# A change to a kernel

A Trainium2 kernel in raw Bass. Each change is traced through the code before it is run; then its result is given, and at the end why.

## The inputs

From the reference program:

~~~python
D_MODEL = 2048
BATCH = 1
SEQ = 256
DEPTH = 1
D_MIX = 2 * D_MODEL
D_A = D_MIX // 2
CHUNK_A = 128
N_GROUPS_A = 16
D_HEAD_A = D_A // N_GROUPS_A
D_SSM = D_MIX - D_A
SSM_HEAD_DIM = 64
N_SSM_HEADS = D_SSM // SSM_HEAD_DIM
N_SSM_GROUPS = 8
HEADS_PER_GROUP = N_SSM_HEADS // N_SSM_GROUPS
D_STATE = 128
SSM_CONV = 4
SSD_CHUNK = 128
D_XBC = D_SSM + 2 * N_SSM_GROUPS * D_STATE
D_IN = 2 * D_A + D_SSM + D_XBC + N_SSM_HEADS
D_FF = 5632
FFN_CONV = 3
D_PLE = 256
EPS = 1e-6
kernel_name = "hybrid_gmlp_ssd_convffn_ple"
_drawn_inputs = setup_inputs
def setup_inputs(seed: int = 0) -> dict:
    key = jax.random.key(seed)
    ks = jax.random.split(key, 32)
    f32 = jnp.float32
    nrm = lambda k, shape, scale: jax.random.normal(k, shape, f32) * scale
    gain = lambda k, n: 1.0 + 0.05 * jax.random.normal(k, (DEPTH, n), f32)
    dt0 = jnp.exp(jax.random.uniform(ks[5], (DEPTH, N_SSM_HEADS), f32,
                                     np.log(1e-3).astype(np.float32), np.log(1e-1).astype(np.float32)))
    dt_bias = dt0 + jnp.log(-jnp.expm1(-dt0))
    return {
        "x": jax.random.normal(ks[0], (BATCH, SEQ, D_MODEL), f32),
        "p": jax.random.normal(ks[1], (DEPTH, BATCH, SEQ, D_PLE), f32),
        "norm_mix_g": gain(ks[2], D_MODEL),
        "w_in": nrm(ks[3], (DEPTH, D_MODEL, D_IN), D_MODEL ** -0.5),
        "ln_a_g": gain(ks[4], D_A),
        "ln_a_b": nrm(ks[6], (DEPTH, D_A), 0.02),
        "w_s": nrm(ks[7], (DEPTH, N_GROUPS_A, CHUNK_A, CHUNK_A), CHUNK_A ** -0.5),
        "b_s": 1.0 + nrm(ks[8], (DEPTH, N_GROUPS_A, CHUNK_A), 0.1),
        "norm_a_g": gain(ks[9], D_A),
        "conv_ssm_w": nrm(ks[10], (DEPTH, SSM_CONV, D_XBC), SSM_CONV ** -0.5),
        "conv_ssm_b": nrm(ks[11], (DEPTH, D_XBC), 0.02),
        "dt_bias": dt_bias,
        "a_log": jnp.log(jax.random.uniform(ks[12], (DEPTH, N_SSM_HEADS), f32, 1.0, 16.0)),
        "d_skip": 1.0 + nrm(ks[13], (DEPTH, N_SSM_HEADS), 0.1),
        "ssm_norm_g": gain(ks[14], D_SSM),
        "w_out": nrm(ks[15], (DEPTH, D_MIX, D_MODEL), D_MIX ** -0.5),
        "norm_ffn_g": gain(ks[16], D_MODEL),
        "w_up": nrm(ks[17], (DEPTH, D_MODEL, 2 * D_FF), D_MODEL ** -0.5),
        "conv_ffn_w": nrm(ks[18], (DEPTH, FFN_CONV, 2 * D_FF), FFN_CONV ** -0.5),
        "conv_ffn_b": nrm(ks[19], (DEPTH, 2 * D_FF), 0.02),
        "w_down": nrm(ks[20], (DEPTH, D_FF, D_MODEL), D_FF ** -0.5),
        "norm_ple_g": gain(ks[21], D_MODEL),
        "w_ple_gate": nrm(ks[22], (DEPTH, D_MODEL, D_MODEL), D_MODEL ** -0.5),
        "w_ple": nrm(ks[23], (DEPTH, D_PLE, D_MODEL), D_PLE ** -0.5),
        "norm_final_g": 1.0 + 0.05 * jax.random.normal(ks[24], (D_MODEL,), f32),
    }
def setup_inputs(seed=0):
    import zlib
    import numpy as np
    out = dict(_drawn_inputs(seed))
    spreads = {}
    factors = {'ln_a_g': 4.049,
     'ln_a_b': 22.097,
     'conv_ssm_b': 4.062,
     'conv_ffn_b': 5.389,
     'norm_ple_g': 8.0}
    for name, (base, spread) in spreads.items():
        noise = np.random.default_rng([zlib.crc32(name.encode()), seed]).standard_normal(out[name].shape)
        drawn = base * np.exp(spread * noise) if base else spread * noise
        out[name] = __import__('jax').numpy.asarray(drawn.astype(out[name].dtype))
    for name, factor in factors.items():
        out[name] = (out[name] * factor).astype(out[name].dtype)
    return out
~~~

## The kernel

This version passes the check below. Parts that the changes do not touch are left out, as marked.

~~~python
from contextlib import ExitStack
import concourse.bass as bass
from concourse import mybir
F32 = mybir.dt.float32
F32R = mybir.dt.float32r
ALU = mybir.AluOpType
ACT = mybir.ActivationFunctionType
AX = mybir.AxisListType
P = 128
SEQ = 256
NT = SEQ // P
D = 2048
KD = D // P
NB = 512
NBLK = D // NB
BT = NB // P
# ... lines 17 to 20 left out
HEADS = GROUPS * HPG
D_FF = 5632
KF = D_FF // P
FB = D_FF // NB
D_PLE = 256
# ... lines 26 to 31 stand in the diff
G0 = Z0 + NBLK
V0 = G0 + GROUPS
O0 = V0 + 2 * NBLK
F0 = O0 + 2 * NBLK
CHUNK_D = (F0 + 2 * FB) * CB
# ... lines 37 to 42 stand in the diff
C_MIX, C_FFN, C_PLE, C_A, C_SSM, C_BS = 0, 16, 32, 48, 64, 80
C_CONV = 96
C_CONVF = C_CONV + GROUPS * BT * 5
N_PRM = C_CONVF + 2 * KF * 4
class Order:
    def __init__(self, sem):
        self.sem, self.n, self.i, self.per = sem, 0, 0, 0
    def mark(self, instruction):
        instruction.then_inc(self.sem, 1)
        self.n += 1
    def wait(self, engine):
        engine.wait_ge(self.sem, self.per * self.i + self.n)
    def enter(self, i, per, first=0):
        self.i, self.per, self.first, self.start = i, per, first, self.n
# ... lines 57 to 61 left out
def build(nc, x, xT, wstream, wdt, prm_d, rows_d, wsT_d, ln_d, pT_d, gf_d, out):
    ctx = ExitStack()
    with ctx:
        def sb(stack, name, shape, dt=F32):
            return stack.enter_context(nc.sbuf_tensor(name, shape, dt))
        def sem(name):
            return ctx.enter_context(nc.semaphore(name))
        h = sb(ctx, "h", [P, NT * D])
        h3 = h[:, :].rearrange("p (t d) -> p t d", t=NT)
        aH = sb(ctx, "aH", [P, KD, SEQ], F32R)
        aL = sb(ctx, "aL", [P, KD, SEQ], F32R)
        raw = sb(ctx, "raw", [P, SLOTS, KC, NB])
        wH = sb(ctx, "wH", [P, SLOTS, KC, NB], F32R)
        wL = sb(ctx, "wL", [P, SLOTS, KC, NB], F32R)
        prm = sb(ctx, "prm", [P, N_PRM])
        ident = sb(ctx, "ident", [P, P])
        ones = sb(ctx, "ones", [P, P])
        rb = sb(ctx, "rb", [P, SEQ])
        dg = sb(ctx, "dg", [P, NT, P])
# ... lines 81 to 89 left out
        half, eps, inv_d, inv_g = (cols(8) for _ in range(4))
# ... lines 91 to 93 left out
        ssP, sP, rP = cols(8, NT, NBLK), cols(2), cols(2)
        ssF, sF, rF = cols(8, NT, NBLK), cols(2), cols(2)
# ... lines 96 to 111 left out
        rows = sb(mix, "rows", [P, 3, HEADS])
# ... lines 113 to 118 left out
        xTs = sb(start, "xTs", [P, KD, SEQ])
        wdtr = sb(start, "wdtr", [P, KD, HEADS])
# ... lines 121 to 149 left out
        junk = cfG[:, :, :].rearrange("p (t a) c -> p t (a c)", t=NT)
        praw = xf[:, 0:KC, 2:2 + SEQ]
        ffn.close()
        last = ExitStack()
        pw = sb(last, "pw", [P, NT, D])
        gate = sb(last, "gate", [P, NT, NB])
        gf = sb(last, "gf", [P, D])
        last.close()
        ps = [ctx.enter_context(nc.psum_tensor(f"ps{n}", [P, NB], F32)) for n in range(8)]
        def tok_bank(block, t):
            return ps[2 * (block % 2) + t]
# ... lines 161 to 169 stand in the diff
        wdth_ready, wdtl_ready, dtmm_done, csmm_done = (
            sem(n) for n in ("wdth_ready", "wdtl_ready", "dtmm_done", "csmm_done"))
        wpad_ready, dtt_ready, dtu_ready, dte_ready, adt_ready, ea_ready = (
            sem(n) for n in ("wpad_ready", "dtt_ready", "dtu_ready", "dte_ready", "adt_ready", "ea_ready"))
        dttr_done = sem("dttr_done")
        cv0_ready, conv_ready, silu_ready = sem("cv0_ready"), sem("conv_ready"), sem("silu_ready")
        ua_ready, diff_done, exp_ready = sem("ua_ready"), sem("diff_done"), sem("exp_ready")
        xtr_done, scores_done, tok_ready = sem("xtr_done"), sem("scores_done"), sem("tok_ready")
        btok_ready, ct_ready = sem("btok_ready"), sem("ct_ready")
        xd_ready, yx_ready, st_done, st_ready = sem("xd_ready"), sem("yx_ready"), sem("st_done"), sem("st_ready")
        m_ready, y_done, y_ready = sem("m_ready"), sem("y_done"), sem("y_ready")
        ssg_ready, rg_ready, yn_ready = sem("ssg_ready"), sem("rg_ready"), sem("yn_ready")
        ytr_done, yh_ready, yl_ready = sem("ytr_done"), sem("yh_ready"), sem("yl_ready")
        ws_in, ws_ready, mv_ready, rs_ready, vn_ready = (
            sem(n) for n in ("ws_in", "ws_ready", "mv_ready", "rs_ready", "vn_ready"))
        sg_done, ya_ready, ssa_ready, yatr_done, yah_ready, yal_ready = (
            sem(n) for n in ("sg_done", "ya_ready", "ssa_ready", "yatr_done", "yah_ready", "yal_ready"))
        sa_ready, ra_ready = sem("sa_ready"), sem("ra_ready")
        hcopy_done, ssh_ready, htr_done, fh_ready, fl_ready = (
            sem(n) for n in ("hcopy_done", "ssh_ready", "htr_done", "fh_ready", "fl_ready"))
        sh_ready, rh_ready = sem("sh_ready"), sem("rh_ready")
        pads_ready, fpads_ready = sem("pads_ready"), sem("fpads_ready")
        fc0_ready, fconv_ready, fsilu_ready, gu_ready, guh_ready, gul_ready = (
# ... lines 193 to 200 stand in the diff
        by_gpsimd = (yx_ready, hcopy_done)
        act_order, dve_order, pool_order = Order(sem("act_order")), Order(sem("dve_order")), Order(sem("pool_order"))
# ... lines 203 to 219 stand in the diff
                pool.sem_inc(first, 1)
            tt = pool.tensor_tensor
            order = pool_order
            def rsqrt(dst, src, inverse, done):
                order.mark(tt(dst, src, inverse[:, 0:NT], ALU.mult))
                order.wait(pool)
                order.mark(tt(dst, dst, eps[:, 0:NT], ALU.add))
                order.wait(pool)
                tt(dst, dst, half[:, 0:NT], ALU.pow).then_inc(done, 1)
            pool.memset(eps, EPS).then_inc(const_ready, 1)
            pool.memset(inv_d, 1.0 / D).then_inc(const_ready, 1)
            pool.memset(inv_g, 1.0 / GC).then_inc(const_ready, 1)
            pool.memset(half, -0.5).then_inc(const_ready, 1)
            pool.memset(ones[:, :], 1.0).then_inc(const_ready, 1)
            pool.memset(ident[:, :], 0.0).then_inc(const_ready, 1)
            pool.wait_ge(const_ready, 6)
            pool.affine_select(out=ident[:, :], in_=ident[:, :], compare_op=ALU.not_equal, fill=1.0, base=0,
                               pattern=[[-1, P]], channel_multiplier=1).then_inc(const_ready, 1)
            pool.affine_select(out=upper[:, :], in_=ones[:, :], compare_op=ALU.is_ge, fill=0.0, base=0,
                               pattern=[[1, P]], channel_multiplier=-1).then_inc(masks_ready, 1)
            pool.affine_select(out=lower[:, :], in_=ones[:, :], compare_op=ALU.is_ge, fill=0.0, base=-1,
                               pattern=[[-1, P]], channel_multiplier=1).then_inc(masks_ready, 1)
            pool.wait_ge(masks_ready, 2)
            pool.tensor_copy(lowerR[:, :], lower[:, :]).then_inc(masks_ready, 1)
            for part in (wdtH, wdtL):
                pool.memset(part[:, :, HEADS:P].bitcast(F32), 0.0).then_inc(wpad_ready, 1)
            pool.wait_ge(ss0_ready, 1)
# ... lines 247 to 252 stand in the diff
            pool.memset(xs[:, :, 0:3], 0.0).then_inc(pads_ready, 1)
            pool.wait_ge(adt_ready, 2)
            pool.wait_ge(ea_ready, 1)
            def ln_factors(i):
                pool.wait_ge(ws_in, i * 32 + 32)
                pool.wait_ge(mv_ready, i + 1)
                order.mark(tt(rs, mv[:, :, 1], eps, ALU.add))
                order.wait(pool)
                tt(rs, rs, half, ALU.pow).then_inc(rs_ready, 1)
                pool.wait_ge(rs_ready, i * 2 + 1)
                tt(nm, mv[:, :, 0], rs, ALU.mult).then_inc(rs_ready, 1)
                pool.affine_select(out=wsT, in_=wsT, compare_op=ALU.is_ge, fill=0.0, base=0,
                                   pattern=[[0, BT], [1, P]], channel_multiplier=-1).then_inc(ws_ready, 1)
            def window(g, one, two):
                if two:
# ... lines 268 to 276 left out
                    order.wait(pool)
# ... lines 278 to 313 left out
            with pool.Fori(0, NBLK) as n:
                pool.wait_ge(dve_evac, n * 2 + (V_O + 2) + 1)
                pool.tensor_copy(h3[:, :, bass.ds(n * NB, NB)], hb).then_inc(hcopy_done, 1)
# ... lines 317 to 320 left out
            for t in range(NT):
                pool.tensor_scalar(dg[:, t, :], ident[:, :], rH[:, t:t + 1], None, ALU.mult).then_inc(dg_ready, 1)
            with pool.Fori(0, NBLK // 2) as i:
                pool.wait_ge(dve_evac, i * 2 + (V_D + 1) + 1)
                pool.tensor_copy(h3[:, :, bass.ds(i * 2 * NB, NB)], hb).then_inc(hcopy_done, 1)
# ... lines 326 to 332 stand in the diff
                act.sem_inc(first, 1)
            fn = act.activation
            order = act_order
            def split(r, j):
                act.wait_ge(raw_in[j], r * 16 + 16)
                act.wait_ge(chunk_used, r * SLOTS + (j + 1 - SLOTS))
                fn(wH[:, j, :, :], raw[:, j, :, :], ACT.Copy).then_inc(wh_ready, 1)
            def splits(lo, hi):
                while lo < hi:
                    if lo % SLOTS == 0 and hi - lo >= 2 * SLOTS:
                        with act.Fori(lo // SLOTS, hi // SLOTS) as r:
                            for j in range(SLOTS):
                                split(r, j)
                        lo = hi // SLOTS * SLOTS
                    else:
                        split(lo // SLOTS, lo % SLOTS)
                        lo += 1
            def evac_high(dst, banks, k0, col):
                for m in range(BT):
                    ins = fn(dst[:, bass.ds(k0 + m, 1), :].rearrange("p a c -> p (a c)"),
# ... lines 353 to 368 stand in the diff
                    if k < 2 * SLOTS:
                        act.wait_ge(raw_in[j], 16)
# ... lines 371 to 386 stand in the diff
                act.wait_ge(chunk_used, (b + 1) * CB)
                for t in range(NT):
                    ins = fn(z4[:, 2 * b:2 * b + 2, t, :], tok_bank(b, t)[:, :].rearrange("p (g c) -> p g c", g=2),
                             ACT.Silu, scale=r0[:, t:t + 1])
                ins.then_inc(act_evac, 1)
# ... lines 392 to 395 left out
                fn(dtT[0:HEADS, :], ps[4][0:HEADS, 0:SEQ], ACT.Copy).then_inc(dtt_ready, 1)
                act.wait_ge(rbmm_done, 1)
                fn(rb[:, :], ps[6][:, 0:SEQ], ACT.Copy).then_inc(rb_ready, 1)
# ... lines 399 to 401 left out
                act.wait_ge(rows_in, 16)
                order.wait(act)
                fn(dte, dte, ACT.Exp, scale=-1.0).then_inc(dte_ready, 1)
                fn(rows[:, 1, :], rows[:, 1, :], ACT.Exp).then_inc(dte_ready, 1)
# ... lines 406 to 408 left out
                fn(ed[:, :], ps[7][:, P:P + HEADS], ACT.Exp).then_inc(ea_ready, 1)
# ... lines 410 to 426 left out
            def y_evac(g):
                act.wait_ge(ytr_done, g)
                for m in range(2):
                    ins = fn(yBH[:, bass.ds(g * 2 + (m - 2), 1), :].rearrange("p a c -> p (a c)"),
                             ps[5][:, m * SEQ:(m + 1) * SEQ], ACT.Copy,
                             scale=prm[:, bass.ds(g * 2 + (C_SSM + m - 2), 1)])
                ins.then_inc(yh_ready, 1)
            def window(g, s, two):
# ... lines 435 to 440 left out
                for m in range(BT):
                    w = C_CONV + 5 * m
                    ins = fn(cv[:, m, :], xs[:, m, 3:3 + SEQ], ACT.Identity,
                             scale=prm[:, bass.ds(g * (5 * BT) + (w + 3), 1)],
# ... lines 445 to 473 left out
            def v_window(i, s, ssd):
                act.wait_ge(chunk_used, i * (2 * CB) + (V0 + 1) * CB)
                act.wait_ge(sg_done, i + 1)
                act.dma_start(wsT, wsT_d[i]).then_inc(ws_in, 16)
                act.dma_start(lnr, ln_d[i].partition_broadcast(P)).then_inc(ws_in, 16)
                if ssd:
                    xtok_evac(GROUPS)
                for t in range(NT):
                    ins = fn(v[:, t, :], tok_bank(0, t)[:, :], ACT.Gelu_apprx_tanh, scale=r0[:, t:t + 1])
                ins.then_inc(act_evac, 1)
                s(0, 2)
                if ssd:
                    state_evac(GROUPS)
                s(2, 5)
                if ssd:
                    gated_norm(GROUPS)
                s(5, 7)
# ... lines 491 to 497 stand in the diff
                ins.then_inc(act_evac, 1)
                s(CB, CB + 3)
                act.wait_ge(ya_ready, i + 1)
# ... lines 501 to 506 stand in the diff
                s(CB + 5, 2 * CB)
            def vu_splits(i):
                def s(lo, hi):
                    for c in range(lo, hi):
# ... lines 511 to 522 stand in the diff
                        split(n * 4 + (3 + 2 * O0 + c // 4), c % 4)
                s(0, CB + 1)
                act.wait_ge(dve_evac, n * 2 + (V_O + 2) + 1)
                for t in range(NT):
                    ins = fn(junk[:, t, :], hb[:, t, :], ACT.Square, accum_out=ssH[:, t, bass.ds(n, 1)])
                ins.then_inc(ssh_ready, 1)
                s(CB + 1, CB + 3)
                act.wait_ge(htr_done, n + 1)
                evac_high(aH, 4, n * BT, C_FFN).then_inc(fh_ready, 1)
                s(CB + 3, 2 * CB)
            act.wait_ge(rbmm_done, 2)
            fn(rb[:, :], ps[6][:, 0:SEQ], ACT.Copy).then_inc(rb_ready, 1)
            act.wait_ge(hcopy_done, NBLK + 1)
            with act.Fori(0, FB) as i:
                for b, cf in enumerate((cfG, cfU)):
                    def s(lo, hi):
                        for c in range(lo, hi):
                            split(i * 4 + (3 + 2 * F0 + 2 * b + c // 4), c % 4)
# ... lines 541 to 543 left out
                    for m in range(BT):
                        w = C_CONVF + 4 * (m + b * KF)
                        ins = fn(cf[:, m, :], xf[:, m, 2:2 + SEQ], ACT.Identity,
                                 scale=prm[:, bass.ds(i * (4 * BT) + (w + 2), 1)],
# ... lines 548 to 566 left out
            for n in range(NBLK):
# ... lines 568 to 574 left out
                if n % 2 == 0:
                    splits(q + 1, q + 6)
                    act.wait_ge(htr_done, NBLK + 1 + n // 2)
                    evac_high(aH, 4, n * BT, C_PLE).then_inc(fh_ready, 1)
# ... lines 579 to 582 left out
            for n in range(NBLK):
                act.wait_ge(chunk_used, CHUNK_P + n + 1)
                for t in range(NT):
                    ins = fn(pw[:, t, n * NB:(n + 1) * NB], tok_bank(n, t)[:, :], ACT.Copy)
                ins.then_inc(act_evac, 1)
                if n == 0:
                    act.dma_start(gf[:, :], gf_d.partition_broadcast(P)).then_inc(gf_in, 16)
                if n == 1:
                    act.wait_ge(htr_done, NBLK + 3)
                    evac_high(aH, 4, 1 * BT, C_PLE).then_inc(fh_ready, 1)
                if n < NBLK - 1:
                    splits(q, q + 1)
                    q += 1
            act.wait_ge(htr_done, NBLK + 4)
            evac_high(aH, 4, 3 * BT, C_PLE).then_inc(fh_ready, 1)
# ... lines 598 to 604 stand in the diff
                    ins = fn(gate[:, t, :], tok_bank(n, t)[:, :], ACT.Sigmoid, scale=rP[:, t:t + 1])
                ins.then_inc(act_evac, 1)
                act.wait_ge(hf_ready, n + 1)
                for t in range(NT):
                    ins = fn(junk[:, t, :], h3[:, t, n * NB:(n + 1) * NB], ACT.Square, accum_out=ssF[:, t, n:n + 1])
                ins.then_inc(ssf_ready, 1)
# ... lines 611 to 616 stand in the diff
                dve.sem_inc(first, 1)
            tt, stt, ts = dve.tensor_tensor, dve.scalar_tensor_tensor, dve.tensor_scalar
            order = dve_order
            def split(r, j):
                dve.wait_ge(wh_ready, r * SLOTS + (j + 1))
                tt(wL[:, j, :, :], raw[:, j, :, :], wH[:, j, :, :].bitcast(F32), ALU.subtract).then_inc(wl_ready, 1)
            def splits(lo, hi):
                while lo < hi:
                    if lo % SLOTS == 0 and hi - lo >= 2 * SLOTS:
                        with dve.Fori(lo // SLOTS, hi // SLOTS) as r:
                            for j in range(SLOTS):
                                split(r, j)
                        lo = hi // SLOTS * SLOTS
                    else:
                        split(lo // SLOTS, lo % SLOTS)
                        lo += 1
            def evac_low(dst, high, banks, k0, col):
                for m in range(BT):
                    ins = stt(dst[:, bass.ds(k0 + m, 1), :].rearrange("p a c -> p (a c)"),
                              ps[banks + m // 2][:, (m % 2) * SEQ:(m % 2 + 1) * SEQ],
                              prm[:, bass.ds(k0 + (col + m), 1)],
# ... lines 638 to 656 stand in the diff
            dve.wait_ge(r0_ready, 1)
            dve.wait_ge(rows_in, 16)
            for t in range(NT):
                ins = stt(dtu[:, t * HEADS:(t + 1) * HEADS], ps[5][:, t * HEADS:(t + 1) * HEADS], r0[:, t:t + 1], rows[:, 0, :],
                          ALU.mult, ALU.add)
# ... lines 662 to 665 left out
            order.wait(dve)
            order.mark(dve.reciprocal(dtq, dtq))
            order.wait(dve)
            order.mark(tt(dte, dte, dtq, ALU.mult))
            order.wait(dve)
            order.mark(tt(dtq, dte, dte, ALU.mult))
            order.wait(dve)
            terms = 8
            order.mark(ts(acc, dtq, 1.0 / (2 * terms + 1), None, ALU.mult))
            for n in range(terms - 1, 0, -1):
                order.wait(dve)
                order.mark(stt(acc, acc, 1.0 / (2 * n + 1), dtq, ALU.add, ALU.mult))
            order.wait(dve)
            order.mark(stt(acc, acc, 1.0, dte, ALU.add, ALU.mult))
            order.mark(ts(dtu, dtu, 0.0, None, ALU.max))
            order.wait(dve)
# ... lines 682 to 707 left out
            def output(g):
# ... lines 709 to 719 left out
                tt(y[:, :, :], y[:, :, :], z4[:, bass.ds(g - 1, 1), :, :].rearrange("p g t c -> p (g t) c"),
                   ALU.mult).then_inc(y_ready, 1)
# ... lines 722 to 729 left out
            def window(g, b, s, two):
                dve.wait_ge(chunk_used, g * CB + (G0 + 1) * CB)
# ... lines 732 to 739 left out
                for tap in (2, 1, 0):
                    for m in range(BT):
                        ins = stt(cv[:, m, :], xs[:, m, tap:tap + SEQ],
                                  prm[:, bass.ds(g * (5 * BT) + (C_CONV + 5 * m + tap), 1)], cv[:, m, :],
                                  ALU.mult, ALU.add)
                    if tap:
                        order.mark(ins)
# ... lines 747 to 754 stand in the diff
                    s(c)
                if two:
                    y_evac(g)
                s(6)
                s(7)
            window(0, 0, lambda c: split(3 + 2 * G0 + c // 4, c % 4), False)
# ... lines 761 to 766 left out
            def v_window(i, s, ssd):
                if ssd:
                    products_evac(GROUPS)
                s(0, 1)
                dve.wait_ge(act_evac, i * 2 + (A_VU + 1))
                for t in range(NT):
                    for gg in range(BT):
                        ins = dve.bn_stats(bst[:, t * BT + gg, :], v[:, t, gg * P:(gg + 1) * P])
                order.mark(ins)
                order.wait(dve)
                s(1, 2)
                for n in range(NT * BT):
                    ins = dve.bn_aggr(mv[:, n, :], bst[:, n, :])
                ins.then_inc(mv_ready, 1)
                s(2, 3)
                dve.wait_ge(rs_ready, i * 2 + 2)
                for t in range(NT):
                    for gg in range(BT):
                        n = t * BT + gg
                        ins = ts(v[:, t, gg * P:(gg + 1) * P], v[:, t, gg * P:(gg + 1) * P],
                                 rs[:, n:n + 1], nm[:, n:n + 1], ALU.mult, ALU.subtract)
                order.mark(ins)
                s(3, 4)
                if ssd:
                    output(GROUPS)
                dve.wait_ge(ws_in, i * 32 + 32)
                order.wait(dve)
                order.mark(tt(v, v, lnr[:, 0, :].unsqueeze(1).broadcast_to([P, NT, NB]), ALU.mult))
                order.wait(dve)
                tt(v, v, lnr[:, 1, :].unsqueeze(1).broadcast_to([P, NT, NB]), ALU.add).then_inc(vn_ready, 1)
                s(4, 7)
                if ssd:
                    y_evac(GROUPS)
                s(7, CB)
            def u_window(i, s):
                s(CB, CB + 1)
                dve.wait_ge(act_evac, i * 2 + (A_VU + 2))
                dve.wait_ge(sg_done, i + 2)
                for t in range(NT):
                    for gg in range(BT):
                        ins = stt(u[:, t, gg * P:(gg + 1) * P], ps[4 + t][:, gg * P:(gg + 1) * P],
                                  prm[:, bass.ds(i * BT + (C_BS + gg), 1)], u[:, t, gg * P:(gg + 1) * P],
                                  ALU.add, ALU.mult)
                ins.then_inc(ya_ready, 1)
                s(CB + 1, CB + 6)
                dve.wait_ge(yah_ready, i + 1)
                evac_low(yAL, yAH, 6, i * BT, C_A).then_inc(yal_ready, 1)
                s(CB + 6, 2 * CB)
            def vu_splits(i):
                def s(lo, hi):
                    for c in range(lo, hi):
                        split(i * 4 + (3 + 2 * V0 + c // 4), c % 4)
                return s
            v_window(0, vu_splits(0), True)
            u_window(0, vu_splits(0))
            with dve.Fori(1, NBLK) as i:
                order.enter(i, 3, 1)
                v_window(i, vu_splits(i), False)
                u_window(i, vu_splits(i))
# ... lines 826 to 834 stand in the diff
                dve.wait_ge(chunk_used, n * (2 * CB) + (O0 + 1) * CB)
                dve.wait_ge(hcopy_done, n + 1)
                dve.wait_ge(ssh_ready, n + 1)
                for t in range(NT):
                    ins = tt(hb[:, t, :], tok_bank(0, t)[:, :], h3[:, t, bass.ds(n * NB, NB)], ALU.add)
                ins.then_inc(dve_evac, 1)
                s(0, CB)
                dve.wait_ge(chunk_used, n * (2 * CB) + (O0 + 2) * CB)
                for t in range(NT):
                    ins = stt(hb[:, t, :], tok_bank(1, t)[:, :], rA[:, t:t + 1], hb[:, t, :], ALU.mult, ALU.add)
                ins.then_inc(dve_evac, 1)
                s(CB, CB + 4)
# ... lines 847 to 852 stand in the diff
            dve.wait_ge(fpads_ready, 1)
            with dve.Fori(0, FB) as i:
                order.enter(i, 2)
                for b, cf in enumerate((cfG, cfU)):
                    def s(lo, hi):
                        for c in range(lo, hi):
                            split(i * 4 + (3 + 2 * F0 + 2 * b + c // 4), c % 4)
                    dve.wait_ge(chunk_used, i * (2 * CB) + (F0 + 1 + b) * CB)
# ... lines 861 to 866 left out
                    for tap in (1, 0):
# ... lines 868 to 871 left out
                        if tap:
                            order.mark(ins)
                            s(2, 3)
                            order.wait(dve)
# ... lines 876 to 895 left out
            for n in range(NBLK):
                q = CHUNK_D + (n + 1) * CF + SLOTS
                dve.wait_ge(chunk_used, CHUNK_D + (n + 1) * CF)
# ... lines 899 to 904 left out
                if n % 2 == 0:
                    splits(q + 1, q + 7)
                    dve.wait_ge(fh_ready, NBLK + 1 + n // 2)
                    evac_low(aL, aH, 4, n * BT, C_PLE).then_inc(fl_ready, 1)
# ... lines 909 to 913 left out
            dve.reduce_sum(sP, ssP, AX.X).then_inc(sp_ready, 1)
            for n in range(1, NBLK):
                splits(q, q + 1)
                q += 1
                if n == 1:
                    dve.wait_ge(fh_ready, NBLK + 3)
                    evac_low(aL, aH, 4, 1 * BT, C_PLE).then_inc(fl_ready, 1)
            dve.wait_ge(fh_ready, NBLK + 4)
# ... lines 922 to 928 stand in the diff
                order.wait(dve)
                tt(h3[:, :, blk], h3[:, :, blk], gate[:, :, :], ALU.add).then_inc(hf_ready, 1)
# ... lines 931 to 955 stand in the diff
                for kk in range(KC):
                    for m in range(BT):
                        out_m = ps[2 * (blk % 2) + m // 2][:, (m % 2) * SEQ:(m % 2 + 1) * SEQ]
                        for n, (w, a) in enumerate(((wH, aH), (wH, aL), (wL, aH))):
                            ins = mm(out_m, w[:, slot, kk, m * P:(m + 1) * P], a[:, k0 + kk, :],
                                     start=first and kk == 0 and n == 0 and m % 2 == 0,
                                     stop=last and kk == KC - 1 and n == 2, skip_group_check=True)
                ins.then_inc(chunk_used, 1)
# ... lines 964 to 981 left out
            def ssd_scores(g):
# ... lines 983 to 990 left out
                for c in range(NT):
                    chunk = slice(c * P, (c + 1) * P)
                    ins = mm(ps[5][:, (c + 1) * P:(c + 2) * P], cv[:, 2, chunk], cv[:, 3, chunk], start=True, stop=True)
                ins.then_inc(scores_done, 1)
            def ssd_states(g):
                pe.wait_ge(btok_ready, g + 1)
                pe.wait_ge(xd_ready, g + 1)
                mm(ps[4][:, 0:GC], btok[:, :], xdd[:, :], start=True, stop=True).then_inc(st_done, 1)
            def ssd_outputs(g):
# ... lines 1000 to 1006 left out
                mm(ps[7][:, 0:GC], ct[:, :], stT[:, :], start=True, stop=True).then_inc(y_done, 1)
            def ssd_transposes(g):
                pe.wait_ge(yn_ready, g + 1)
                for m in range(2):
                    for t in range(NT):
# ... lines 1012 to 1017 stand in the diff
                for c in range(CB):
                    if b == 0:
                        pe.wait_ge(al_ready, 2 * c + 2)
                    tok_chunk(b * CB + c, c % SLOTS, aH, aL, KC * c, b, c == 0, c == CB - 1)
            pe.wait_ge(wdtl_ready, 1)
# ... lines 1023 to 1029 left out
            pe.wait_ge(act_evac, A_Z + 3)
# ... lines 1031 to 1136 left out
            with pe.Fori(0, NBLK // 2) as i:
                for b in range(2):
                    pe.wait_ge(dve_evac, i * 2 + (V_D - 1 + b) + 1)
                    for c in range(CF):
                        if KC * c % BT == 0:
                            pe.wait_ge(gul_ready, KC * c // BT + 1 + 1)
# ... lines 1143 to 1148 left out
            def late_transposes(n, before):
                pe.wait_ge(dve_evac, V_D + n + 1 + 1)
                pe.wait_ge(fl_ready, before + 1)
                transposes(h3[:, :, n * NB:(n + 1) * NB], 4).then_inc(htr_done, 1)
            pe.wait_ge(pl_ready, 1)
            for n in range(NBLK):
                pe.wait_ge(dve_evac, V_D + NBLK - 1 + min(n, 1) + 1)
                if n >= 2:
                    pe.wait_ge(act_evac, A_P + n - 1)
                q = CHUNK_P + n
                tok_chunk(q, q % SLOTS, pH, pL, 0, n, True, True)
                if n == 0:
                    late_transposes(1, NBLK + 2)
            late_transposes(3, NBLK + 3)
            def e_block(q, n, first):
# ... lines 1164 to 1170 stand in the diff
                e_block(CHUNK_E + n * CB, n, n == 0)
def blocks_of(np, w, chunk_rows):
    k, n = w.shape
    w = w.reshape(k // chunk_rows, KC, P, n // NB, NB)
    return w.transpose(3, 0, 2, 1, 4).reshape(n // NB, k // chunk_rows, P, KC * NB)
def kernel(**inputs):
# ... lines 1177 to 1203 left out
    prm = np.concatenate([
# ... lines 1205 to 1226 left out
~~~

## The check

Each version is built for the chip and then run in the instruction-level simulator with its race detector on. The run must end, and the outputs must be finite and agree with the reference within bounds. A version can fail by a data race, a semaphore race, a deadlock, NaN or inf, wrong values, a read of memory that it has not written, or a refusal by the build. The simulator fills memory that was never written with NaN and refuses most reads of bytes that still belong to an earlier tile. The race detector takes semaphore waits and drains, with what follows from them, as order. Queue order serves between TensorE's matmuls and transposes, except in the row-tile case below; on another engine it does not order a compute instruction's write after an earlier compute instruction's read, whatever the distance. It also counts as data races, when nothing orders them, two engines on one PSUM bank and 32-partition quadrant, reads included; two matmuls from different row tiles of one tiling mode into one bank and quadrant; and two Pool instructions in which different Q7 cores both read or both write the same 16 partitions, the cores being counted from each operand's start partition. A wait on an engine's compute instruction covers its earlier compute instructions. Most reads of SBUF or PSUM bytes last written under another tensor's name are refused, padding included.

## Change 1, to the kernel above

~~~diff
--- before.py
+++ after.py
@@ -26,6 +26,7 @@
 EPS = 1e-6
 KC = 2
 SLOTS = 4
+XT_CUTS = (0, 2, 4, 8, 12)
 CB = KD // KC
 CF = KF // KC
 Z0 = 0
@@ -37,6 +38,7 @@
 CHUNK_P = CHUNK_D + NBLK * CF
 CHUNK_E = CHUNK_P + NBLK
 CHUNKS = CHUNK_E + NBLK * CB
+WARM = 16
 AHEAD = 12
 A_Z, A_VU, A_P, A_E = 0, 4, 12, 16
 V_G, V_O, V_F, V_D = 0, 8, 16, 38
@@ -161,9 +163,11 @@
         raw_in = [sem(f"raw_in{j}") for j in range(SLOTS)]
         wh_ready, wl_ready, chunk_used = sem("wh_ready"), sem("wl_ready"), sem("chunk_used")
         act_evac, dve_evac = sem("act_evac"), sem("dve_evac")
-        xT_in = [sem(f"xT_in{j}") for j in range(4)]
-        prm_in, rows_in, x_in, wdt_in, x2_in = (sem(n) for n in ("prm_in", "rows_in", "x_in", "wdt_in", "x2_in"))
-        const_ready, masks_ready = sem("const_ready"), sem("masks_ready")
+        xT_in = [sem(f"xT_in{j}") for j in range(len(XT_CUTS))]
+        gain_in, prm_in, rows_in, wdt_in = (sem(n) for n in ("gain_in", "prm_in", "rows_in", "wdt_in"))
+        x_in = [sem(f"x_in{t}") for t in range(NT)]
+        x2_in = [sem(f"x2_in{pair}") for pair in range(2)]
+        const_ready, masks_ready, warm_ready = sem("const_ready"), sem("masks_ready"), sem("warm_ready")
         ah_ready, al_ready = sem("ah_ready"), sem("al_ready")
         ss0_ready, r0_ready, dg_ready, rbmm_done, rb_ready = (
             sem(n) for n in ("ss0_ready", "r0_ready", "dg_ready", "rbmm_done", "rb_ready"))
@@ -193,8 +197,9 @@
             sem(n) for n in ("fc0_ready", "fconv_ready", "fsilu_ready", "gu_ready", "guh_ready", "gul_ready"))
         p_in, ph_ready, pl_ready, gf_in = sem("p_in"), sem("ph_ready"), sem("pl_ready"), sem("gf_in")
         ssp_ready, sp_ready, rp_ready = sem("ssp_ready"), sem("sp_ready"), sem("rp_ready")
-        hf_ready, ssf_ready, sf_ready, rf_ready, out_ready, stored = (
-            sem(n) for n in ("hf_ready", "ssf_ready", "sf_ready", "rf_ready", "out_ready", "stored"))
+        e0_done, hf_ready, hg_ready, ssf_ready, sf_ready, rf_ready, out0_ready, out1_ready, stored = (
+            sem(n) for n in ("e0_done", "hf_ready", "hg_ready", "ssf_ready", "sf_ready", "rf_ready", "out0_ready",
+                             "out1_ready", "stored"))
         by_tensor = (y_done, sg_done, diff_done)
         by_vector = (y_ready, yl_ready, gul_ready, yal_ready, fl_ready, dve_evac)
         by_scalar = (st_ready, ssh_ready)
@@ -203,17 +208,30 @@
         block = ctx.enter_context(nc.Block())
         @block.sync
         def _(sp):
+            sp.dma_start(prm[:, 0:C_CONV], prm_d[:, 0:C_CONV]).then_inc(gain_in, 16)
+            for j, (k0, k1) in enumerate(zip(XT_CUTS, XT_CUTS[1:] + (KD,))):
+                sp.dma_start(xTs[:, k0:k1, :], xT[:, k0:k1, :]).then_inc(xT_in[j], 16)
+                if j < SLOTS:
+                    sp.dma_start(raw[:, j, :, :], wstream[j]).then_inc(raw_in[j], 16)
+            sp.dma_start(wdtr[:, :, :], wdt).then_inc(wdt_in, 16)
+            def refill(r, j):
+                sp.wait_ge(wl_ready, r * SLOTS + (j + 1 - SLOTS))
+                sp.dma_start(raw[:, j, :, :], wstream[r * SLOTS + j]).then_inc(raw_in[j], 16)
             for j in range(SLOTS):
-                sp.dma_start(raw[:, j, :, :], wstream[j]).then_inc(raw_in[j], 16)
-            sp.dma_start(wdtr[:, :, :], wdt).then_inc(wdt_in, 16)
-            with sp.Fori(1, CHUNKS // SLOTS) as r:
+                refill(1, j)
+                t, half = j // 2, slice(j % 2 * D // 2, (j % 2 + 1) * D // 2)
+                sp.dma_start(h3[:, t, half], x[t * P:(t + 1) * P, half]).then_inc(x_in[t], 16)
+            sp.dma_start(rows[:, :, :], rows_d.partition_broadcast(P)).then_inc(rows_in, 16)
+            sp.dma_start(prm[:, C_CONV:N_PRM], prm_d[:, C_CONV:N_PRM]).then_inc(prm_in, 16)
+            with sp.Fori(2, CHUNKS // SLOTS) as r:
                 for j in range(SLOTS):
-                    sp.wait_ge(wl_ready, r * SLOTS + (j + 1 - SLOTS))
-                    sp.dma_start(raw[:, j, :, :], wstream[r * SLOTS + j]).then_inc(raw_in[j], 16)
-            for t in range(NT):
-                sp.wait_ge(out_ready, t + 1)
-                sp.dma_start(out[t * P:(t + 1) * P, :], h3[:, t, :]).then_inc(stored, 16)
-            sp.wait_ge(stored, 16 * NT)
+                    refill(r, j)
+            for half in range(2):
+                blk = slice(half * D // 2, (half + 1) * D // 2)
+                for t, final in enumerate((out0_ready, out1_ready)):
+                    sp.wait_ge(final, half + 1)
+                    sp.dma_start(out[t * P:(t + 1) * P, blk], pw[:, t, blk]).then_inc(stored, 16)
+            sp.wait_ge(stored, 16 * 2 * NT)
         @block.gpsimd
         def _(pool):
             for first in by_gpsimd:
@@ -247,6 +265,7 @@
             rsqrt(r0, ss0, inv_d, r0_ready)
             pool.wait_ge(r0_ready, 1)
             pool.wait_ge(const_ready, 7)
+            pool.wait_ge(warm_ready, 1)
             for t in range(NT):
                 pool.tensor_scalar(dg[:, t, :], ident[:, :], r0[:, t:t + 1], None, ALU.mult).then_inc(dg_ready, 1)
             pool.wait_ge(dttr_done, 1)
@@ -326,7 +345,7 @@
             pool.wait_ge(sp_ready, 1)
             rsqrt(rP, sP, inv_d, rp_ready)
             pool.wait_ge(sf_ready, 1)
-            rsqrt(rF, sF, inv_d, rf_ready)
+            tt(rF, sF, half[:, 0:NT], ALU.pow).then_inc(rf_ready, 1)
         @block.scalar
         def _(act):
             for first in by_scalar:
@@ -353,16 +372,12 @@
                              ps[banks + m // 2][:, (m % 2) * SEQ:(m % 2 + 1) * SEQ], ACT.Copy,
                              scale=prm[:, bass.ds(k0 + (col + m), 1)])
                 return ins
-            for j in range(4):
-                act.dma_start(xTs[:, 4 * j:4 * j + 4, :], xT[:, 4 * j:4 * j + 4, :]).then_inc(xT_in[j], 16)
-                if j == 0:
-                    act.dma_start(prm[:, :], prm_d).then_inc(prm_in, 16)
-            act.dma_start(h3, x.rearrange("(t p) d -> p t d", p=P)).then_inc(x_in, 16)
-            act.dma_start(rows[:, :, :], rows_d.partition_broadcast(P)).then_inc(rows_in, 16)
-            act.wait_ge(prm_in, 16)
+            act.wait_ge(const_ready, 5)
+            fn(dg[:, 0, 0:1], ones[:, 0:1], ACT.Copy).then_inc(warm_ready, 1)
+            act.wait_ge(gain_in, 16)
             for k in range(KD):
-                if k % 4 == 0:
-                    act.wait_ge(xT_in[k // 4], 16)
+                if k in XT_CUTS:
+                    act.wait_ge(xT_in[XT_CUTS.index(k)], 16)
                 fn(aH[:, k, :], xTs[:, k, :], ACT.Copy, scale=prm[:, C_MIX + k:C_MIX + k + 1]).then_inc(ah_ready, 1)
                 if k % 2 == 1:
                     j = k // 2 % SLOTS
@@ -371,16 +386,17 @@
                         fn(wH[:, j, :, :], raw[:, j, :, :], ACT.Copy).then_inc(wh_ready, 1)
                     else:
                         split(1, j)
-            act.wait_ge(x_in, 16)
             act.wait_ge(al_ready, KD)
             for t in range(NT):
+                split(2, 2 * t)
+                split(2, 2 * t + 1)
+                act.wait_ge(x_in[t], 32)
                 ins = fn(xTs[:, t * 8:t * 8 + 8, :].rearrange("p a b -> p (a b)"), h3[:, t, :], ACT.Square,
                          accum_out=ss0[:, t:t + 1])
             ins.then_inc(ss0_ready, 1)
             act.wait_ge(wdt_in, 16)
             fn(wdtH[:, :, 0:HEADS], wdtr[:, :, :], ACT.Copy).then_inc(wdth_ready, 1)
-            for j in range(SLOTS):
-                split(2, j)
+            act.wait_ge(prm_in, 16)
             act.wait_ge(r0_ready, 1)
             for b in range(NBLK):
                 q0 = AHEAD + b * CB
@@ -491,7 +507,11 @@
                 if ssd:
                     y_evac(GROUPS)
                 s(7, CB)
-            def u_window(i, s):
+            def load_residual(n):
+                act.dma_start(h3[:, :, n * NB:(n + 1) * NB],
+                              x.rearrange("(t p) d -> p t d", p=P)[:, :, n * NB:(n + 1) * NB])\
+                    .then_inc(x2_in[n // 2], 16)
+            def u_window(i, s, last):
                 act.wait_ge(chunk_used, i * (2 * CB) + (V0 + 2) * CB)
                 for t in range(NT):
                     ins = fn(u[:, t, :], tok_bank(1, t)[:, :], ACT.Gelu_apprx_tanh, scale=r0[:, t:t + 1])
@@ -501,6 +521,10 @@
                 for t in range(NT):
                     ins = fn(v[:, t, :], u[:, t, :], ACT.Square, accum_out=ssA[:, t, bass.ds(i, 1)])
                 ins.then_inc(ssa_ready, 1)
+                if last:
+                    act.wait_ge(ssa_ready, NBLK)
+                    load_residual(0)
+                    load_residual(1)
                 s(CB + 3, CB + 5)
                 act.wait_ge(yatr_done, i + 1)
                 evac_high(yAH, 6, i * BT, C_A).then_inc(yah_ready, 1)
@@ -511,12 +535,14 @@
                         split(i * 4 + (3 + 2 * V0 + c // 4), c % 4)
                 return s
             v_window(0, vu_splits(0), True)
-            u_window(0, vu_splits(0))
-            with act.Fori(1, NBLK) as i:
+            u_window(0, vu_splits(0), False)
+            with act.Fori(1, NBLK - 1) as i:
                 v_window(i, vu_splits(i), False)
-                u_window(i, vu_splits(i))
-            act.wait_ge(ssa_ready, NBLK)
-            act.dma_start(h3, x.rearrange("(t p) d -> p t d", p=P)).then_inc(x2_in, 16)
+                u_window(i, vu_splits(i), False)
+            v_window(NBLK - 1, vu_splits(NBLK - 1), False)
+            u_window(NBLK - 1, vu_splits(NBLK - 1), True)
+            load_residual(2)
+            load_residual(3)
             with act.Fori(0, NBLK) as n:
                 def s(lo, hi):
                     for c in range(lo, hi):
@@ -598,7 +624,7 @@
             splits(q, q + CB)
             q += CB
             act.wait_ge(rp_ready, 1)
-            for n in range(NBLK):
+            for n in range(NBLK - 1):
                 act.wait_ge(chunk_used, CHUNK_E + (n + 1) * CB)
                 act.wait_ge(hf_ready, n)
                 for t in range(NT):
@@ -611,6 +637,22 @@
                 hi = min(q + CB, CHUNKS)
                 splits(q, hi)
                 q = hi
+            act.wait_ge(hf_ready, NBLK - 1)
+            for t in range(NT):
+                if t == 0:
+                    act.wait_ge(e0_done, 1)
+                else:
+                    act.wait_ge(chunk_used, CHUNKS)
+                fn(gate[:, t, :], tok_bank(NBLK - 1, t)[:, :], ACT.Sigmoid, scale=rP[:, t:t + 1]).then_inc(act_evac, 1)
+            for t in range(NT):
+                act.wait_ge(hf_ready, NBLK + t)
+                fn(junk[:, t, :], h3[:, t, D - NB:D], ACT.Square, accum_out=ssF[:, t, NBLK - 1:NBLK])\
+                    .then_inc(ssf_ready, 1)
+            act.wait_ge(hg_ready, 1)
+            act.wait_ge(rf_ready, 1)
+            for half in range(2):
+                blk = slice(half * D // 2, (half + 1) * D // 2)
+                fn(pw[:, 1, blk], pw[:, 1, blk], ACT.Copy, scale=rF[:, 1:2]).then_inc(out1_ready, 1)
         @block.vector
         def _(dve):
             for first in by_vector:
@@ -638,19 +680,21 @@
                               high[:, bass.ds(k0 + m, 1), :].rearrange("p a c -> p (a c)").bitcast(F32),
                               ALU.mult, ALU.subtract)
                 return ins
-            dve.wait_ge(prm_in, 16)
+            dve.wait_ge(gain_in, 16)
             for k in range(KD):
-                if k % 4 == 0:
-                    dve.wait_ge(xT_in[k // 4], 16)
+                if k in XT_CUTS:
+                    dve.wait_ge(xT_in[XT_CUTS.index(k)], 16)
                 dve.wait_ge(ah_ready, k + 1)
                 stt(aL[:, k, :], xTs[:, k, :], prm[:, C_MIX + k:C_MIX + k + 1], aH[:, k, :].bitcast(F32),
                     ALU.mult, ALU.subtract).then_inc(al_ready, 1)
                 if k % 2 == 1:
                     split(k // 2 // SLOTS, k // 2 % SLOTS)
+            splits(2 * SLOTS, AHEAD)
+            dve.wait_ge(prm_in, 16)
             dve.wait_ge(wdth_ready, 1)
             tt(wdtL[:, :, 0:HEADS], wdtr[:, :, :], wdtH[:, :, 0:HEADS].bitcast(F32),
                ALU.subtract).then_inc(wdtl_ready, 1)
-            splits(2 * SLOTS, AHEAD + (NBLK - 1) * CB)
+            splits(AHEAD, AHEAD + (NBLK - 1) * CB)
             q = AHEAD + (NBLK - 1) * CB
             splits(q, q + 2)
             dve.wait_ge(dttr_done, 1)
@@ -747,8 +791,11 @@
                         order.wait(dve)
                     else:
                         ins.then_inc(conv_ready, 1)
-                for c in range(1, 3):
-                    s(c)
+                    if tap == 1 and not two:
+                        s(1)
+                if two:
+                    s(1)
+                s(2)
                 if two:
                     output(g)
                 for c in range(3, 6):
@@ -826,9 +873,8 @@
             order.leave(NBLK - 1)
             dve.wait_ge(ssa_ready, NBLK)
             dve.reduce_sum(sA, ssA, AX.X).then_inc(sa_ready, 1)
-            dve.wait_ge(x2_in, 16)
             dve.wait_ge(ra_ready, 1)
-            with dve.Fori(0, NBLK) as n:
+            def o_window(n):
                 def s(lo, hi):
                     for c in range(lo, hi):
                         split(n * 4 + (3 + 2 * O0 + c // 4), c % 4)
@@ -847,6 +893,11 @@
                 dve.wait_ge(fh_ready, n + 1)
                 evac_low(aL, aH, 4, n * BT, C_FFN).then_inc(fl_ready, 1)
                 s(CB + 4, 2 * CB)
+            dve.wait_ge(x2_in[0], 32)
+            o_window(0)
+            dve.wait_ge(x2_in[1], 32)
+            with dve.Fori(1, NBLK) as n:
+                o_window(n)
             dve.wait_ge(ssh_ready, NBLK + 1)
             dve.reduce_sum(sH, ssH, AX.X).then_inc(sh_ready, 1)
             dve.wait_ge(rb_ready, 2)
@@ -922,7 +973,8 @@
             evac_low(aL, aH, 4, 3 * BT, C_PLE).then_inc(fl_ready, 1)
             splits(q, q + CB)
             q += CB
-            for n in range(NBLK):
+            dve.wait_ge(gf_in, 16)
+            for n in range(NBLK - 1):
                 blk = slice(n * NB, (n + 1) * NB)
                 dve.wait_ge(act_evac, A_E + n + 1)
                 order.mark(tt(gate[:, :, :], gate[:, :, :], pw[:, :, blk], ALU.mult))
@@ -931,25 +983,41 @@
                 hi = min(q + CB, CHUNKS)
                 splits(q, hi)
                 q = hi
-            dve.wait_ge(ssf_ready, NBLK)
-            dve.reduce_sum(sF, ssF, AX.X).then_inc(sf_ready, 1)
-            dve.wait_ge(gf_in, 16)
+                dve.wait_ge(hf_ready, n + 1)
+                tt(pw[:, :, blk], h3[:, :, blk], gf[:, blk].unsqueeze(1).broadcast_to([P, NT, NB]), ALU.mult)
+            blk = slice(D - NB, D)
+            for t in range(NT):
+                dve.wait_ge(act_evac, A_E + NBLK + t)
+                order.mark(tt(gate[:, t, :], gate[:, t, :], pw[:, t, blk], ALU.mult))
+                order.wait(dve)
+                tt(h3[:, t, blk], h3[:, t, blk], gate[:, t, :], ALU.add).then_inc(hf_ready, 1)
+            dve.wait_ge(hf_ready, NBLK + 1)
+            tt(pw[:, :, blk], h3[:, :, blk], gf[:, blk].unsqueeze(1).broadcast_to([P, NT, NB]),
+               ALU.mult).then_inc(hg_ready, 1)
+            dve.wait_ge(ssf_ready, NBLK + 1)
+            order.mark(dve.reduce_sum(sF, ssF, AX.X))
+            order.wait(dve)
+            ts(sF, sF, 1.0 / D, EPS, ALU.mult, ALU.add).then_inc(sf_ready, 1)
+            dve.wait_ge(hg_ready, 1)
             dve.wait_ge(rf_ready, 1)
-            for t in range(NT):
-                stt(h3[:, t, :], h3[:, t, :], rF[:, t:t + 1], gf[:, :], ALU.mult, ALU.mult).then_inc(out_ready, 1)
+            for half in range(2):
+                blk = slice(half * D // 2, (half + 1) * D // 2)
+                ts(pw[:, 0, blk], pw[:, 0, blk], rF[:, 0:1], None, ALU.mult).then_inc(out0_ready, 1)
         @block.tensor
         def _(pe):
             for first in by_tensor:
                 pe.sem_inc(first, 1)
             mm = pe.matmul
-            def tok_chunk(chunk, slot, high, low, k0, blk, first, last):
+            def tok_chunk(chunk, slot, high, low, k0, blk, first, last, tile_done=None):
                 pe.wait_ge(wl_ready, chunk + 1)
-                for kk in range(KC):
-                    for t in range(NT):
-                        tok = slice(t * P, (t + 1) * P)
+                for t in range(NT):
+                    tok = slice(t * P, (t + 1) * P)
+                    for kk in range(KC):
                         for n, (a, w) in enumerate(((high, wH), (high, wL), (low, wH))):
                             ins = mm(tok_bank(blk, t)[:, :], a[:, k0 + kk, tok], w[:, slot, kk, :],
                                      start=first and kk == 0 and n == 0, stop=last and kk == KC - 1 and n == 2)
+                    if t == 0 and tile_done is not None:
+                        ins.then_inc(tile_done, 1)
                 ins.then_inc(chunk_used, 1)
             def ch_chunk(chunk, slot, k0, blk, first, last):
                 pe.wait_ge(wl_ready, chunk + 1)
@@ -1012,6 +1080,9 @@
                         ins = pe.transpose(ps[5][:, m * SEQ + t * P:m * SEQ + (t + 1) * P], y[:, t, m * P:(m + 1) * P],
                                            ident[:, :])
                 ins.then_inc(ytr_done, 1)
+            pe.wait_ge(const_ready, 7)
+            for _ in range(WARM):
+                mm(ps[7][:, 0:P], ones[:, :], ident[:, :], start=True, stop=True)
             for b in range(NBLK):
                 if b >= 2:
                     pe.wait_ge(act_evac, A_Z + b - 1)
@@ -1164,7 +1235,8 @@
                 for c in range(CB):
                     if first and c == 6:
                         pe.wait_ge(fl_ready, NBLK + 4 + 1)
-                    tok_chunk(q + c, c % SLOTS, aH, aL, KC * c, n, c == 0, c == CB - 1)
+                    tok_chunk(q + c, c % SLOTS, aH, aL, KC * c, n, c == 0, c == CB - 1,
+                              e0_done if n == NBLK - 1 and c == CB - 1 else None)
             pe.wait_ge(fl_ready, NBLK + 3 + 1)
             for n in range(NBLK):
                 pe.wait_ge(act_evac, A_P + 3 + n)
~~~

### Trace

1. Hunks in order.
   - `XT_CUTS` and `WARM` are constants.
   - Semaphores: `xT_in` becomes 5, `x_in` 2, `x2_in` 2. New ones are `gain_in`, `warm_ready`, `e0_done`, `hg_ready`, `out0_ready`, `out1_ready`.
   - The SP queue takes over the start loads, peels `refill(1, j)`, and stores `pw` instead of `h3`.
   - Pool waits `warm_ready` before `dg`, and `rF` becomes one pow.
   - ACT gets a warm Copy into `dg`, new start waits, and `split(2, ·)` moved before the squares.
   - ACT `load_residual` in four blocks, and the last v/u window peeled.
   - ACT tail per token tile, with a final scale of `pw[:, 1]`.
   - DVE start waits, `splits(8, 12)` moved, `s(1)` moved in `window`, `o_window(0)` peeled, and a new tail on `pw`.
   - PE `tok_chunk` loops swapped, with `tile_done`; 16 warm matmuls into `ps[7]`; `e0_done`.

2. SP start. Are all first chunks and cuts loaded? The zip gives (0,2), (2,4), (4,8), (8,12), (12,16), five DMAs for five semaphores, with `raw` slots 0..3 in between. `refill(1, j)` waits `wl_ready >= j+1`. DVE reaches that after `gain_in`, `xT_in` and `raw_in[j]`, all issued earlier on the queue. Could the x loads behind it stall? At j=3 the wait is `wl_ready >= 4`, made by DVE at k=7, which needs nothing from x. Closed.

3. Shared counts. `x_in[t]` gets two DMAs and is waited only at 32; `x2_in[pair]` likewise; `stored` gets four and is waited at 64. The Trainium skill's DMA page warns that an intermediate value of a shared semaphore names no bytes; only full totals are used here. Closed.

4. Gains. `prm[:, 0:96]` arrives with `gain_in`. The start reads columns 0..15 only. Columns from 96 are read by the conv code, and both ACT and DVE pass `wait_ge(prm_in, 16)` before their later phases. Closed.

5. ACT start. `wait_ge(const_ready, 5)`: the Pool memsets run eps, inv_d, inv_g, half, ones, so the fifth is `ones`, and a wait covers earlier ones. The write to `dg[:, 0, 0:1]` precedes Pool's overwrite through `warm_ready`. `if k in XT_CUTS` at k=0,2,4,8,12 matches the cuts.

6. Can `split(2, j)` before the squares deadlock? It waits `raw_in[j] >= 48` and `chunk_used >= j+5`. At j=3 this is 8: PE chunks 0..7 need `al_ready` 16 and `wl_ready` 8, both made in the k loop. `refill(2, 3)` waits `wl_ready >= 8`. DVE's `splits(8, 12)` has length 4, under 2*SLOTS, so it unrolls, then `splits(12, 36)` is Fori(3, 9). Each chunk is split once. DVE waits `prm_in` only after chunk 11, and that DMA has no later dependency. The squares overwrite `xTs` after `al_ready >= 16`. Closed.

7. PE warm-up. `ones` and `ident` are F32, complete at `const_ready` 7, and Pool gives all seven before waiting `ss0_ready`. `ps[7][:, 0:P]` is written by PE alone with start and stop; its later readers follow later PE writes. No reader exists yet, so there is no bank conflict.

8. `tok_chunk`. For t=0 then t=1, kk 0..1, three products each. The start falls on the first product of each bank, the stop on the last, and the per-bank order is unchanged. `tile_done` goes on the sixth matmul of t=0, `chunk_used` on the last of t=1, so no instruction gets two increments.

9. DVE `s(1)`. With `two` true the order is 1, 2 as before. With `two` false, `s(1)` is emitted in the tap 1 pass and then 2, so each index appears once. Could it wait on an ACT split that itself waits for `conv_ready`? For g=0 it is chunk 45, which needs ACT's split with `chunk_used >= 42`. The ACT and PE window lines around it are left out, so the order there cannot be shown. No printed line makes ACT's chunk 45 split depend on `conv_ready`. An open risk.

10. Residual loads. Blocks 0 and 1 are issued after `ssa_ready >= 4`, before `yatr_done`; blocks 2 and 3 after it. Does something in `h` still have a reader? `z4` is last read by `output(GROUPS)` in window 0, well before. PE's last transposes read `u`, whose allocation is left out; only an alias of `u` on `h` would race, and only on blocks 0 and 1, since blocks 2 and 3 are issued after `yatr_done`. The DVE add for block 0 follows `x2_in[0] >= 32`, blocks 1..3 follow `x2_in[1] >= 32`. Pool's `h3` copies follow `dve_evac` of those adds. DVE's first window does not need loads 2 and 3, and ACT issues these before its own Fori, so there is no cycle.

11. The peeled v/u windows. ACT runs 0, then Fori 1..2, then 3. All waits are absolute in i, and `split(i*4 + ...)` accepts a plain integer as window 0 does. Totals are unchanged.

12. Tail counts. E blocks 0..2 bring `act_evac` to 19, then t=0 gives 20 and t=1 gives 21; DVE waits `A_E + NBLK + t` = 20, 21. `hf_ready` is 3, then 4, 5; ACT's squares wait 4 and 5. `ssf_ready` is 3, then 4, 5; DVE waits 5. PE block 3 waits `act_evac >= 18`, the evacuation of E block 1 from the same banks. All meet.

13. PSUM in the tail. Block 3 uses `ps[2]` and `ps[3]`. ACT reads `ps[2]` after `e0_done`, when only `ps[3]` is still being written. A different bank, so the collision rule of the Trainium skill's PSUM page is kept. `ps[3]` waits `chunk_used >= CHUNKS`.

14. `gate` and `junk`. ACT rewrites `gate` after `hf_ready >= 3`, past DVE's read of block 2. The square for t=0 writes `junk` while DVE may read `gate[:, 1]`. Do they overlap? `junk` is a view of `cfG`, and its offset against `gate` is left out. `pw` itself cannot hold it: in the passing loop `junk` is written at n=0, before `pw` blocks 1..3 are read. Overlap with `gf` is excluded too, since `gf` was read after every square. No printed line places `junk` on `gate`.

15. `pw` reuse. Block n is read by the gate product, marked and waited, before `h3 * gf` overwrites it. `h3` is read after `hf_ready >= n+1`. The last block waits 5. `gf_in` is waited first. ACT and DVE both wait `hg_ready`, which covers the earlier unmarked DVE writes, then `rf_ready`. ACT scales tile 1, DVE tile 0; disjoint bytes.

16. Values. `sF` becomes sum/D + EPS after an ordered reduce; Pool raises it to `half` = -0.5; the output is h·gf·rF. Same formula as before. `half` as a loop name is local to the SP, ACT and DVE functions and does not touch Pool's. Stores wait `out0_ready` and `out1_ready` at 1 and 2, one per half, and each half is scaled before its increment.

17. Weighing. No certain fault was found. The riskiest new access is the scaling of `pw[:, 1]` on ACT after DVE's unmarked products, closed by `act.wait_ge(hg_ready, 1)`. What remains are hidden lines: the ACT window order around `s(1)` and the placement of `u` and `junk`. The forecast is a pass.

Verdict before the run: it passes the check (chance of passing: 84 in 100).

### Result

The version passed the check.

## Why change 1 passed

A near version failed with a semaphore race:

~~~text
SemaphoreRace: DVE (I-9020) waits for semaphore $118 x2_in >= 16, which can be met by Activation (I-1347) (incremented it to 16) and also by Activation (I-1370) (incremented it to 64): on hardware the wait may pass after either.
~~~

From that version to this one:

~~~diff
--- before.py
+++ after.py
@@ -165,6 +165,7 @@
         act_evac, dve_evac = sem("act_evac"), sem("dve_evac")
         xT_in = [sem(f"xT_in{j}") for j in range(len(XT_CUTS))]
-        gain_in, prm_in, rows_in, wdt_in, x2_in = (sem(n) for n in ("gain_in", "prm_in", "rows_in", "wdt_in", "x2_in"))
+        gain_in, prm_in, rows_in, wdt_in = (sem(n) for n in ("gain_in", "prm_in", "rows_in", "wdt_in"))
         x_in = [sem(f"x_in{t}") for t in range(NT)]
+        x2_in = [sem(f"x2_in{pair}") for pair in range(2)]
         const_ready, masks_ready, warm_ready = sem("const_ready"), sem("masks_ready"), sem("warm_ready")
         ah_ready, al_ready = sem("ah_ready"), sem("al_ready")
@@ -509,5 +510,6 @@
             def load_residual(n):
                 act.dma_start(h3[:, :, n * NB:(n + 1) * NB],
-                              x.rearrange("(t p) d -> p t d", p=P)[:, :, n * NB:(n + 1) * NB]).then_inc(x2_in, 16)
+                              x.rearrange("(t p) d -> p t d", p=P)[:, :, n * NB:(n + 1) * NB])\
+                    .then_inc(x2_in[n // 2], 16)
             def u_window(i, s, last):
                 act.wait_ge(chunk_used, i * (2 * CB) + (V0 + 2) * CB)
@@ -873,5 +875,5 @@
             dve.reduce_sum(sA, ssA, AX.X).then_inc(sa_ready, 1)
             dve.wait_ge(ra_ready, 1)
-            with dve.Fori(0, NBLK) as n:
+            def o_window(n):
                 def s(lo, hi):
                     for c in range(lo, hi):
@@ -880,5 +882,4 @@
                 dve.wait_ge(hcopy_done, n + 1)
                 dve.wait_ge(ssh_ready, n + 1)
-                dve.wait_ge(x2_in, n * 16 + 16)
                 for t in range(NT):
                     ins = tt(hb[:, t, :], tok_bank(0, t)[:, :], h3[:, t, bass.ds(n * NB, NB)], ALU.add)
@@ -893,4 +894,9 @@
                 evac_low(aL, aH, 4, n * BT, C_FFN).then_inc(fl_ready, 1)
                 s(CB + 4, 2 * CB)
+            dve.wait_ge(x2_in[0], 32)
+            o_window(0)
+            dve.wait_ge(x2_in[1], 32)
+            with dve.Fori(1, NBLK) as n:
+                o_window(n)
             dve.wait_ge(ssh_ready, NBLK + 1)
             dve.reduce_sum(sH, ssH, AX.X).then_inc(sh_ready, 1)
~~~

The four residual loads into `h3` are where this could most easily have broken. DMAs issued by one engine may finish in any order, and each raises its semaphore by up to 16 separate engine increments.

The near version put all four on one `x2_in` and waited `n * 16 + 16` in the loop. The message names the wait `x2_in >= 16`, which can be met by Activation I-1347 (to 16) and also by I-1370 (to 64). So 16 does not show that block 0 has landed.

Here `.then_inc(x2_in[n // 2], 16)` gives each pair its own semaphore. `dve.wait_ge(x2_in[0], 32)` stands before `o_window(0)`, and `dve.wait_ge(x2_in[1], 32)` before `Fori(1, NBLK)`. Each value is the full total of its semaphore (2 loads of 16), so it means that both loads landed, in whatever order. Block 1 is covered because DVE passed the first wait already.

The deciding rule, that only the full count proves the data landed and a partial count on a semaphore shared by DMAs that can be in flight together proves nothing about one of them, comes from the Trainium skill's DMA page; the message shows the checker enforcing it.

The tail is kept by `e0_done`, `hg_ready` and the per-tile `hf_ready` and `act_evac` counts.

On a chip. No chip run of this version is shown, and a pass in the simulator leaves that open.

The trace in hindsight. The forecast was right. Step 3 decided it: "only full totals are used here" holds for `x_in` (32), `x2_in` (32) and `stored` (64), and step 10 ties those waits to the blocks.

Step 10 stands in "only an alias of `u` on `h` would race" for blocks 0 and 1 alone, but it does not say why `yAH` and `yAL` are excluded, which `evac_high(yAH, 6, ...)` and DVE's `evac_low(yAL, yAH, 6, ...)` still write after loads 0 and 1. The kernel before the change also passed, and there the product that `rA` scales in each O window is still to be formed from them while `h3` holds the residual, so they cannot lie on `h`. The matmul lines of that product are left out, so this is inferred from the printed DVE lines.

Steps 9, 10 and 14 rested on left-out lines: the ACT window around chunk 45, the place of `u`, and the place of `junk` against `gate`. For the simulated build the pass settles all three doubts, without showing the addresses.

To carry over. When one load is split into several DMAs that share a semaphore, check that every wait asks for the full total of all DMAs that can be in flight on it, or that each group waited on separately has its own semaphore.
